# A change to a kernel

A Trainium2 kernel in raw Bass. Each change is traced through the code before it is run; then its result is given, and at the end why.

## The inputs

From the reference program:

~~~python
D_MODEL = 1024
BATCH = 1
SEQ = 512
DEPTH = 1
N_META = 16
BLOCK = 128
PAD = BLOCK - N_META
CHUNK = 64
HG_HEADS = D_MODEL // 128
HG_DK = 128
HG_DV = 128
HG_KDIM = HG_HEADS * HG_DK
HG_WIDTH = HG_HEADS * HG_DV
DA_HEADS = D_MODEL // 128
DA_D = 64
DA_WIDTH = DA_HEADS * 2 * DA_D
ROPE_DIM = DA_D // 4
ROPE_THETA = 500000.0
EPS = 1e-6
PROJ_SIZES = (HG_KDIM, HG_KDIM, HG_WIDTH, HG_WIDTH,
              DA_WIDTH, DA_WIDTH, DA_WIDTH, DA_WIDTH, D_MODEL, D_MODEL)
PROJ_WIDTH = sum(PROJ_SIZES)
kernel_name = "hgrn2_diffattn_gated_hybrid"
_drawn_inputs = setup_inputs
def setup_inputs(seed: int = 0) -> dict:
    key = jax.random.key(seed)
    ks = jax.random.split(key, 14)
    f32 = jnp.float32
    nrm = lambda k, shape, s: jax.random.normal(k, shape, f32) * s
    return {
        "x": nrm(ks[0], (BATCH, SEQ, D_MODEL), 1.0),
        "meta_tokens": nrm(ks[1], (N_META, D_MODEL), 1.0),
        "norm_g": 1.0 + nrm(ks[2], (DEPTH, D_MODEL), 0.02),
        "w_in": nrm(ks[3], (DEPTH, D_MODEL, PROJ_WIDTH), D_MODEL ** -0.5),
        "hg_lb_logits": nrm(ks[4], (DEPTH + 1, HG_KDIM), 0.5),
        "hg_norm_g": 1.0 + nrm(ks[5], (DEPTH, HG_DV), 0.02),
        "da_lambda": nrm(ks[6], (DEPTH, 4, DA_D), 0.1),
        "da_norm_g": 1.0 + nrm(ks[7], (DEPTH, 2 * DA_D), 0.02),
        "w_branch_a": nrm(ks[8], (DEPTH, HG_WIDTH, D_MODEL), HG_WIDTH ** -0.5),
        "w_branch_b": nrm(ks[9], (DEPTH, DA_WIDTH, D_MODEL), DA_WIDTH ** -0.5),
        "w_out": nrm(ks[10], (DEPTH, D_MODEL, D_MODEL), D_MODEL ** -0.5),
        "final_g": 1.0 + nrm(ks[11], (D_MODEL,), 0.02),
    }
def setup_inputs(seed=0):
    import zlib
    import numpy as np
    out = dict(_drawn_inputs(seed))
    spreads = {}
    factors = {'norm_g': 3.44, 'hg_norm_g': 8.0, 'da_norm_g': 8.0, 'final_g': 2.827}
    for name, (base, spread) in spreads.items():
        noise = np.random.default_rng([zlib.crc32(name.encode()), seed]).standard_normal(out[name].shape)
        drawn = base * np.exp(spread * noise) if base else spread * noise
        out[name] = __import__('jax').numpy.asarray(drawn.astype(out[name].dtype))
    for name, factor in factors.items():
        out[name] = (out[name] * factor).astype(out[name].dtype)
    return out
~~~

## The kernel

This version passes the check below. Parts that the changes do not touch are left out, as marked.

~~~python
from dataclasses import dataclass
import numpy as np
import concourse.bass as bass
from concourse import mybir
F32 = mybir.dt.float32
F32R = mybir.dt.float32r
BF16 = mybir.dt.bfloat16
U8 = mybir.dt.uint8
ALU = mybir.AluOpType
ACT = mybir.ActivationFunctionType
AX = mybir.AxisListType
P = 128
D = 1024
SEQ = 512
META = 16
TOK = META + SEQ
KT = D // P
HEADS = D // P
CH = SEQ // P
NT = CH + 1
EPS = 1e-6
LAM_INIT = 0.2
DA_D = 64
SCALE = DA_D ** -0.5
ROPE_DIM = DA_D // 4
ROPE_THETA = 500000.0
NEG = -1e30
HUGE = 3e38
LEVELS = [1 << i for i in range(7)]
SCRATCH = 4096
X_ORDER = (0, 1, CH, 2, 3)
HQ, HF, HI, HZ, AQ, AK, AV, AZ, GA, GB = (i * D for i in range(10))
UNIT = 1024
BLK = 512
SLOTS = 7
UNIT_SLOTS = 4
SLOT_OF = (0, 2, 3, 1)
SETS = 2
UNITS = 4
PARTS = 7
PAIRS = ((HI, HZ), (AV, AZ), (HF, HQ), (AK, AQ))
PAIRS_A_HEAD = len(PAIRS)
PART_ORDER = (0, 1, 4, 5, 3, 6, 2)
T_ORDER = (1, 5, 2, 4)
BY_VECTOR = (0, 1, 5, 6)
BY_DMA = (3, 2, 4)
FIRST = 2 * UNITS
UNITS_END = FIRST + 2 * UNITS
GATES = KT - 2
HEAD_PAIRS = PAIRS_A_HEAD * HEADS - 2
ALL_PAIRS = HEAD_PAIRS + GATES
B0 = UNITS_END + PARTS * ALL_PAIRS + 1
OPENED = 2 * UNITS
LOWS_OPENED = UNITS + 1
ORDER = [(d, 0) for d in range(4)] + [(d, 1) for d in range(4)] + [(d, j) for d in range(4, KT) for j in range(2)]
BRANCH_UNITS = len(ORDER)
# ... lines 57 to 62 stand in the diff
AT_STEPS = ["s0", "s1", "values", "t0", "s2", "a0", "t1", "a1", "t2", "s3", "a2", "t3", "a3", "turn"]
HG, AT = len(HG_STEPS), len(AT_STEPS)
FIRST_HG_AT = dict(zip(HG_STEPS, (2, 6, 10, 14, 17, 20, 23, 27, 29, 31, 35, 51)))
FIRST_AT_AT = dict(zip(AT_STEPS, (16, 16, 28, 31, 32, 34, 34, 36, 37, 40, 43, 48, 50, 57)))
HG_AT = dict(zip(HG_STEPS, (2, 7, 11, 14, 18, 22, 25, 28, 30, 33, 35, 52)))
AT_AT = dict(zip(AT_STEPS, (27, 27, 28, 33, 33, 35, 35, 37, 37, 39, 42, 46, 48, 55)))
@dataclass(frozen=True)
class Pair:
    q: object
    set: int
    loads: object
    gate: int = 0
    fours: object = 0
    adds: object = 0
def pair_of(h, p):
    q, loads = PAIRS_A_HEAD * h - 2 + p, 2 * h + 2 + p // 2
    if p % PAIRS_A_HEAD == PAIRS_A_HEAD - 1:
        return Pair(q, p % 2, loads, 0, h + 1 + p // PAIRS_A_HEAD)
    return Pair(q, p % 2, loads, 0, 0, (PAIRS_A_HEAD - 1) * h + p - 1)
def gate_pair(n):
    return Pair(HEAD_PAIRS + n, n % 2, 2 * HEADS + 2 + n // 2, n, HEADS + n + 1)
def constants():
    ident = np.eye(P, dtype=np.float32)
    q, k = np.arange(P)[:, None], np.arange(P)[None, :]
    bias = np.zeros((P, SEQ), np.float32)
    bias[:, SEQ - P:] = np.where(k <= q, np.float32(0), np.float32(NEG))
    masks = np.zeros((P, len(LEVELS), 2, 2, P // 2), np.uint8)
    s = np.arange(P)[:, None]
    j = np.arange(P // 2)[None, :]
    for i, m in enumerate(LEVELS):
        for back in range(2):
            t = (j // m) * 2 * m + m * (1 - back) + j % m
            masks[:, i, back, :, :] = ((s // (2 * m) == t // (2 * m)) & ((s // m) % 2 == back))[:, None, :]
    half = ROPE_DIM // 2
    inv = np.float32(ROPE_THETA) ** (-np.arange(half, dtype=np.float32) * np.float32(2.0) / np.float32(ROPE_DIM))
    ang = np.arange(TOK, dtype=np.float32)[None, :] * inv.astype(np.float32)[:, None]
    cos, sin = np.cos(ang), np.sin(ang)
    rope = np.zeros((P, 2, TOK), np.float32)
# ... lines 101 to 105 left out
def build(nc, x, meta_tokens, norm_g, w_in, lb_logits, hg_norm_g, da_lambda, da_norm_g,
# ... lines 107 to 120 left out
    w_hi, o = at("w_hi", [P, UNIT_SLOTS, UNIT], F32R, o)
    w_lo, o = at("w_lo", [P, UNIT_SLOTS, UNIT], F32R, o)
    region_o = o
    x_in, o2 = at("x_in", [P, NT, D], F32, region_o)
    g_in, o2 = at("g_in", [P, D], F32, o2)
    x_sq, o2 = at("x_sq", [P, D], F32, o2)
# ... lines 127 to 131 left out
    y_out, o3 = at("y_out", [P, CH, D], F32, region_o)
    y_sq, o3 = at("y_sq", [P, SEQ], F32, o3)
# ... lines 134 to 175 left out
    g_fin, o2 = at("g_fin", [P, D], F32, region_h)
# ... lines 177 to 181 left out
    m_hi, o2 = at("m_hi", [P, KT, SEQ], F32R, base)
    m_lo, o2 = at("m_lo", [P, KT, SEQ], F32R, o2)
    ob_hi, o2 = at("ob_hi", [P, KT, SEQ], F32R, base + 33792)
    x_res, o2 = at("x_res", [P, CH, D], F32, o2)
# ... lines 186 to 192 left out
    ss, ms, rstd, half_neg, ss2 = (cols(NT) for _ in range(5))
    nb, l_1, l_2, e_l = (cols(CH) for _ in range(4))
    nb_meta, r_2, c_2 = cols(2), cols(1), cols(1)
    ps = nc.alloc_psum_tensor("ps", [P, 8, 512], F32)
    def bank(i):
        return ps[:, i, :]
# ... lines 199 to 207 left out
    left_stored, right_stored = sem("left_stored"), sem("right_stored")
# ... lines 209 to 247 left out
    o_done, o_taken, o_sq, o_half, o_gained, o_ms, o_rstd, y_left, y_right = (sem(n) for n in (
        "o_done", "o_taken", "o_sq", "o_half", "o_gained", "o_ms", "o_rstd", "y_left", "y_right"))
# ... lines 250 to 274 left out
    def unit_hi(act, r, loads, slot, free, negate=False):
# ... lines 276 to 278 left out
        act.activation(w_hi[:, slot, :], raw_at(r), ACT.Copy).then_inc(hi_ready, 1)
        if negate:
            act.activation(w_lo[:, slot, :], raw_at(r), ACT.Copy, scale=-1.0).then_inc(unit_neg, 1)
    def unit_lo(eng, n, r, slot, ready):
        eng.wait_ge(hi_ready, n)
        eng.tensor_tensor(w_lo[:, slot, :], raw_at(r), w_hi[:, slot, :].bitcast(F32), ALU.subtract).then_inc(ready, 1)
    def part_hi(act, pr, *js):
        for j in js:
# ... lines 287 to 299 left out
            act.activation(part_at(w_hi, j), part_src(pr, j), ACT.Copy).then_inc(pair_hi[j], 1)
            if by_dma(pr, j):
                act.activation(part_at(w_lo, j), part_src(pr, j), ACT.Copy, scale=-1.0).then_inc(part_neg[j], 1)
    def part_lo(dve, pr, *js):
        for j in js:
            dve.wait_ge(pair_hi[j], pr.q + 1)
            dve.tensor_tensor(part_at(w_lo, j), part_src(pr, j), part_at(w_hi, j).bitcast(F32), ALU.subtract) \
                .then_inc(pair_lo[j], 1)
    def sum_2(dve, pr):
# ... lines 309 to 312 left out
        dve.tensor_tensor(a_11, w_sum[:, pr.set, :], a_11, ALU.add).then_inc(sum2_made, 1)
    def sum_4(dve, pr):
# ... lines 315 to 317 left out
        dve.tensor_tensor(a_1[:, BLK:], a_1[:, 0:BLK], a_1[:, BLK:], ALU.add).then_inc(sum4_made, 1)
    def walk(t, at_e, *dims):
        return bass.AP(t.tensor, t.offset + at_e, [list(t.ap[0])] + [list(d) for d in dims])
    HALF = SEQ // 2
# ... lines 322 to 342 left out
    with block:
        @block.sync
        def _(sp):
# ... lines 346 to 379 left out
            for i in range(CH):
                sp.dma_start(x_in[:, i, :], x[i * P:(i + 1) * P, :]).then_inc(x_loaded[i], 16)
                if i == 0:
                    sp.dma_start(g_in[:, :], norm_g.to_broadcast([P, D])).then_inc(norm_in, 16)
# ... lines 384 to 401 left out
            columns(0, HZ, 1)
            sp.wait_ge(lo_ready, 3)
            columns(0, AV, 2)
            sp.wait_ge(lo_ready, 4)
            columns(0, AZ, 3)
            sp.wait_ge(lo_ready, LOWS_OPENED)
            sp.wait_ge(unit_added[0], 16)
            sp.sem_inc(slot_free, 1)
            load_set(pair_of(0, 2), 1, PAIRS[2])
            sp.wait_ge(unit_added[1], 16)
            sp.wait_ge(unit_added[2], 16)
            sp.sem_inc(slot_free, 1)
            load_set(pair_of(0, 3), 1, PAIRS[3])
            with sp.Fori(0, HEADS - 2) as i:
                loads_of_head(i + 1, False)
            loads_of_head(HEADS - 1, True)
            for n in range(GATES):
                before = gate_pair(n - 2) if n >= 2 else pair_of(HEADS - 1, n + 2)
                load_pair(gate_pair(n), before, n + 2, (GA, GB))
            sp.dma_start(g_fin[:, :], final_g.rearrange("(a n) -> a n", a=1).to_broadcast([P, D])) \
                .then_inc(xres_loaded, 16)
            for u, (d, j) in enumerate(ORDER):
                if u < 4:
                    before = gate_pair(GATES - 2 + u // 2)
                    sp.wait_ge(pair_lo[6], before.q + 1)
                    if u % 2 == 1:
                        sp.wait_ge(*low_done(before, 2))
                        sp.wait_ge(*low_done(before, 4))
                else:
                    sp.wait_ge(lo_ready, LOWS_OPENED + u - 3)
                load(u % 4, (w_branch_a, w_branch_b)[j][d:d + 1, :, :])
            for half in range(2):
                for c in range(4):
                    u = BRANCH_UNITS + 4 * half + c
                    sp.wait_ge(lo_ready, LOWS_OPENED + u - 3)
                    load(u % 4, w_out[4 * half + c:4 * half + c + 1, :, :])
                if half == 0:
                    for i in range(CH):
# ... lines 440 to 446 stand in the diff
        def _(pool):
            pool.memset(half_neg, -0.5).then_inc(g_pre, 1)
            for tail in (pT[:, CH, :], v_b[:, CH, :], v_a[:, CH, :], k_tok[:, CH - 1, :]):
                pool.memset(tail, 0.0).then_inc(g_pre, 1)
            pool.wait_ge(g_pre, 1)
            for n, i in enumerate(X_ORDER):
                m = P if i < CH else META
                pool.wait_ge(x_ms, n + 1)
                pool.tensor_tensor(rstd[0:m, i:i + 1], ms[0:m, i:i + 1], half_neg[0:m, 0:1], ALU.pow) \
                    .then_inc(x_rstd, 1)
            def add_unit(n, r, slot):
                pool.wait_ge(unit_neg, n + 1)
                pool.sem_inc(adds_begun, 1)
                pool.dma_start(w_lo[:, slot, :], raw_at(r), accum_op=ALU.add).then_inc(unit_added[n], 16)
            def add_s3(pr):
                r = 2 * pr.set
                pool.wait_ge(w_loaded[r], 16 * pr.loads)
                pool.wait_ge(w_loaded[r + 1], 16 * pr.loads)
                pool.sem_inc(adds_begun, 1)
                pool.dma_start(raw_at(r + 1)[:, 0:BLK], raw_at(r)[:, 0:BLK], accum_op=ALU.add) \
                    .then_inc(s3_added[pr.set], 16)
            def add_s1(pr):
                pool.wait_ge(base_loaded[pr.set], sets_done(pr))
                pool.wait_ge(late_loaded[pr.set], sets_done(pr))
                pool.sem_inc(adds_begun, 1)
                pool.dma_start(w_sum[:, pr.set, :], raw_at(2 * pr.set + 1)[:, BLK:], accum_op=ALU.add) \
                    .then_inc(s1_added[pr.set], 16)
            def add_part(pr, j):
                pool.wait_ge(part_neg[j], pr.adds if j == 4 else pr.q + 1)
                pool.sem_inc(adds_begun, 1)
                pool.dma_start(part_at(w_lo, j), part_src(pr, j), accum_op=ALU.add).then_inc(part_added[j], 16)
            def rstd_pow(n):
                pool.wait_ge(ms_ready, n)
                pool.tensor_tensor(rstd[:, 0:CH], ms[:, 0:CH], half_neg[:, 0:CH], ALU.pow).then_inc(rstd_ready, 1)
            def head(h):
                p_0, p_1_, p_2, p_3 = (pair_of(h, p) for p in range(PAIRS_A_HEAD))
                for pr, after, ahead in ((p_0, p_1_, p_2), (p_1_, p_2, p_3)):
                    add_part(pr, 4)
# ... lines 485 to 524 left out
            for t in range(CH):
                pool.wait_ge(o_ms, t + 1)
                pool.tensor_tensor(rstd[:, t:t + 1], ms[:, t:t + 1], half_neg[:, 0:1], ALU.pow).then_inc(o_rstd, 1)
        @block.tensor
        def _(pe):
            def three(dst, w, rhs, start, stop):
                pe.matmul(dst, w[0], rhs[0], start=start, stop=False, skip_group_check=True)
                pe.matmul(dst, w[0], rhs[1], start=False, stop=False, skip_group_check=True)
                return pe.matmul(dst, w[1], rhs[0], start=False, stop=stop, skip_group_check=True)
# ... lines 534 to 559 left out
            def recurrent_in(s, b, k):
                if b:
                    return tuple(backwards(a, k) for a in (uT_hi, uT_lo))
                return tuple(a[:, k, META if s == 1 else 0:META + HALF] for a in (uT_hi, uT_lo))
            def section(s, slot, ks):
                for k in ks:
                    w = tuple(a[:, slot, k * P:(k + 1) * P] for a in (w_hi, w_lo))
                    if s in (0, 1, 4):
                        for b in range(2):
                            last = three(recurrent_out(s, b), w, recurrent_in(s, b, k), k == 0 and (s, b) != (1, 1),
                                         k == KT - 1)
                    elif s % 2 == 0:
                        for b in range(2):
                            rhs = tuple(a[:, k, b * (TOK // 2):(b + 1) * (TOK // 2)] for a in (uT_hi, uT_lo))
                            last = three(PAIR[:, b, :], w, rhs, k == 0, k == KT - 1)
                    else:
                        rhs = tuple(a[:, k, META:TOK] for a in (uT_hi, uT_lo))
                        last = three(bank(2), w, rhs, k == 0, k == KT - 1)
# ... lines 578 to 593 left out
            def part(pr, j, half, meta):
# ... lines 595 to 609 left out
                for k in (2 * half, 2 * half + 1):
                    if j in (0, 3):
                        dst = bank(0)[:, from_:META + HALF]
                        rhs = tuple(a[:, (0 if j == 0 else KT // 2) + k, from_:META + HALF] for a in (uT_hi, uT_lo))
                    elif j == 6:
                        dst = bank(2)[:, 0:HALF]
                        rhs = tuple(a[:, KT // 2 + k, META + HALF:TOK] for a in (uT_hi, uT_lo))
                    else:
                        dst = bank(2)[:, 0:HALF] if j == 1 else chain_of(pr)
                        rhs = tuple(a[:, T_ORDER.index(j), k, :] for a in (t_hi, t_lo))
                    w = tuple(part_at(a, j)[:, k * P:(k + 1) * P] for a in (w_hi, w_lo))
                    last = three(dst, w, rhs, j in (0, 1) and k == 0, k == KT // 2 - 1)
# ... lines 622 to 638 left out
            def half_section(s, half):
                pe.wait_ge(lo_ready, s + 1)
                pe.wait_ge(u_ready_lo, (3, NT)[half])
                for k in range(KT):
                    last = three(recurrent_out(s, half), tuple(a[:, s + 3 & 3, k * P:(k + 1) * P] for a in (w_hi, w_lo)),
# ... lines 644 to 849 left out
            for u, (d, j) in enumerate(ORDER):
                if u == 0:
                    pe.wait_ge(c21_taken, ALL_PAIRS - 1)
                elif u == 1:
                    pe.wait_ge(c11_taken, ALL_PAIRS)
                elif u == 2:
                    pe.wait_ge(c12_out, ALL_PAIRS)
                elif u == 3:
                    pe.wait_ge(c21_taken, ALL_PAIRS)
                elif (d, j) == (0, 1):
                    pe.wait_ge(oalo_ready, 8)
                if d >= 4:
                    pe.wait_ge(y_taken, 2 * (d - 4) + j + 1)
                pe.wait_ge(lo_ready, LOWS_OPENED + u + 1)
                for k in range(KT):
                    w = tuple(a[:, SLOT_OF[u % 4], k * P:(k + 1) * P] for a in (w_hi, w_lo))
                    last = three(bank(Y_BANKS[j][d % 4]), w, tuple(a[:, k, :] for a in branches[j]), k == 0, k == KT - 1)
                last.then_inc(w_used, 2)
                if u == 0:
                    for half in range(2):
                        part(gate_pair(GATES - 1), 4, half, False)
            pe.wait_ge(y_taken, 2 * KT - 4)
            def project(j, c, t):
                for k in range(2):
                    mt = tuple(a[:, 2 * c + k, t * P:(t + 1) * P] for a in (m_hi, m_lo))
                    ws = tuple(a[:, SLOT_OF[c], 512 * k:512 * (k + 1)] for a in (w_hi, w_lo))
                    last = three(bank(OUT_BANKS[j][t]), mt, ws, c == 0 and k == 0, c == 3 and k == 1)
                return last
            for c in range(4):
                pe.wait_ge(lo_ready, LOWS_OPENED + BRANCH_UNITS + c + 1)
                pe.wait_ge(mlo_ready, 2 * c + 2)
                for t in range(CH):
                    last = project(0, c, t)
                    if c == 3 and t < CH - 1:
                        last.then_inc(o_done, 1)
                last.then_inc(w_used, 2)
            pe.wait_ge(y_taken, 2 * KT)
            for t in range(CH):
# ... lines 888 to 894 stand in the diff
            act.dma_start(ident[:, :], c_ident).then_inc(ident_in, 16)
            act.dma_start(x_in[0:META, CH, :], meta_tokens).then_inc(meta_in, 16)
            act.wait_ge(g_pre, 1)
            act.activation(warm, half_neg, ACT.Square)
            act.sem_inc(og_ready, 2)
            act.sem_inc(hg_done, HG)
            act.sem_inc(at_done, AT)
            act.sem_inc(gate_ready, 2)
            def square_x(n):
                i = X_ORDER[n]
                m = P if i < CH else META
                act.wait_ge(*((x_loaded[i], 16) if i < CH else (meta_in, 16)))
                if n > 0:
                    act.wait_ge(x_squared, n)
                act.activation(x_sq[0:m, :], x_in[0:m, i, :], ACT.Square, accum_out=ss[0:m, i:i + 1]) \
                    .then_inc(x_squared, 1)
            def turned_x(n):
                i = X_ORDER[n]
                act.wait_ge(x_turned, n + 1)
                if i == CH:
                    act.activation(uT_hi[:, :, 0:META], bank(3)[:, 0:KT * META].rearrange("p (k t) -> p k t", k=KT),
                                   ACT.Copy).then_inc(u_ready_hi, 1)
                    return
                for g in range(2):
                    ins = act.activation(uT_hi[:, 4 * g:4 * g + 4, META + i * P:META + (i + 1) * P],
                                         bank(4 + 2 * (i % 2) + g).rearrange("p (k t) -> p k t", k=4), ACT.Copy)
                ins.then_inc(u_ready_hi, 1)
            square_x(0)
            square_x(1)
            square_x(2)
            turned_x(0)
            square_x(3)
            turned_x(1)
            unit_hi(act, 0, 1, 3, None)
            turned_x(2)
            square_x(4)
            turned_x(3)
# ... lines 932 to 940 left out
            def first_take(s):
                act.wait_ge(w_used, 2 * s + 2)
                if s == 0:
                    act.activation(kk[:, 0:META], ps[:, 0, 0:META], ACT.Tanh, scale=0.5)
                    act.activation(pair(kk[:, META:]), ps[:, 0:2, META:META + HALF], ACT.Tanh, scale=0.5) \
# ... lines 946 to 948 left out
                elif s == 1:
                    act.activation(q_1[:, :, 0:P], bank(2).rearrange("p (c t) -> p c t", c=CH), ACT.Copy) \
                        .then_inc(sec_taken, 1)
                elif s == 2:
                    act.activation(pair(kT[:, :]), PAIR, ACT.Copy).then_inc(sec_taken, 1)
                else:
                    act.activation(qT[:, :], bank(2), ACT.Copy).then_inc(sec_taken, 1)
            def take_first(s):
                act.wait_ge(w_used, FIRST + 2 * (s - 4) + 2)
                if s == 4:
                    act.activation(vT_a[:, 0:META], ps[:, 0, 0:META], ACT.Copy)
                    act.activation(pair(vT_a[:, META:]), ps[:, 0:2, META:META + HALF], ACT.Copy).then_inc(sec_taken, 1)
                elif s == 6:
                    act.activation(pair(vT_b[:, :]), PAIR, ACT.Copy).then_inc(sec_taken, 1)
                else:
                    act.wait_ge(gate_ready, 2 if s == 5 else 3)
                    act.activation(th_z[:, :], bank(2), ACT.Tanh, scale=0.5).then_inc(th_ready, 1)
            def t_high(i, sum_, n):
                act.wait_ge(sum_, n)
                act.activation(t_hi[:, i, :, :], t_raw[:, i, :, :], ACT.Copy).then_inc(t_hi_ready, 1)
# ... lines 969 to 978 left out
            def save_p1(pr):
                act.wait_ge(w_used, used(pr, 1))
                act.wait_ge(c22_out, pr.q)
                act.activation(p_1[:, :], bank(2)[:, 0:HALF], ACT.Copy).then_inc(p1_saved, 1)
            def save_p50(pr):
                act.wait_ge(w_used, used(pr, 5))
                act.wait_ge(c12_out, pr.q)
                act.activation(p_50[:, :], chain_of(pr), ACT.Copy).then_inc(p50_saved, 1)
            def seed(pr, normed=None):
# ... lines 988 to 992 left out
                act.activation(chain_of(pr), bank(0)[:, META:META + HALF], ACT.Copy, scale=-1.0) \
                    .then_inc(seeded, 1)
            def gate_11(d, pr):
                act.wait_ge(w_used, used(pr, 3))
                act.activation(gates_at(d)[0][:, 0:HALF], bank(0)[:, META:META + HALF], ACT.Tanh, scale=0.5) \
                    .then_inc(c11_taken, 1)
            def gate_21(d, pr):
                act.wait_ge(w_used, used(pr, 4))
                act.activation(gates_at(d)[1][:, 0:HALF], chain_of(pr), ACT.Tanh, scale=0.5) \
                    .then_inc(c21_taken, 1)
            def gate_rest(d, pr):
# ... lines 1004 to 1006 left out
                act.activation(g_b[:, HALF:], g_b[:, HALF:], ACT.Tanh, scale=0.5)
                act.activation(g_a[:, HALF:], g_a[:, HALF:], ACT.Tanh, scale=0.5).then_inc(g_tanh, 1)
            def f_of(h):
                hcol = bass.ds(h, 1)
                act.activation(f[:, :], kk[:, :], ACT.Identity, scale=f_mul[:, hcol], bias=f_add[:, hcol])
                act.activation(kk[:, :], kk[:, :], ACT.Identity, scale=f_neg[:, hcol], bias=f_mul[:, hcol]) \
                    .then_inc(f_ready, 1)
            def square(h, branch, b, done, step):
                act.wait_ge(done, step)
                act.activation(sq[:, :, :].rearrange("p c d -> p (c d)"), bank(b), ACT.Square) \
                    .then_inc(o_squared, 1)
            def norm(h, branch, b):
# ... lines 1019 to 1021 left out
                for c in range(CH):
                    ins = act.activation(on[:, c, :], bank(b)[:, c * P:(c + 1) * P], ACT.Copy, scale=rstd[:, c:c + 1])
                ins.then_inc(on_ready, 1)
            def exps(h, b):
                act.wait_ge(nb_ready, 4 * h + b + 1)
                n = n_keys(b)
                for comp in range(2):
                    e, at_nb = (e1, e2)[comp][:, b % 2, 0:n], 2 * (b % 2) + comp
                    act.activation(e, e, ACT.Exp, bias=nb[:, at_nb:at_nb + 1], scale=-1.0,
                                   accum_out=(l_1, l_2)[comp][:, b:b + 1]).then_inc(exp_done, 1)
            def probs_out(h, b):
                act.wait_ge(at_done, atn(h, f"t{b}"))
                if b == 0:
                    act.activation(v_b[0:META, CH, :], bank(B_T)[0:META, 256:256 + P], ACT.Copy)
                act.activation(pT[:, 0:b + 1, :].rearrange("p j q -> p (j q)"), bank(B_T)[:, 0:(b + 1) * P], ACT.Copy)
                act.activation(pT[0:META, CH, :], bank(B_T if b < CH - 1 else B_A)[0:META, 3 * P:], ACT.Copy) \
                    .then_inc(pT_ready, 1)
            def values_out(h, b, v, done, step, ready):
                act.wait_ge(done, step)
                act.activation(v[:, 0:CH, :].rearrange("p c d -> p (c d)"), bank(b), ACT.Copy).then_inc(ready, 1)
            def rotated_hi(h, n):
                act.wait_ge(rotated, 2 * h + n + 1)
                act.activation((kT_hi, qT_hi)[n][:, :], (kT, qT)[n][:, :], ACT.Copy).then_inc(rothi_ready, 1)
            def c_11(h, p, last):
# ... lines 1046 to 1048 left out
                if p == 0:
                    act.wait_ge(hg_done, hg(h - 1, "values"))
                    act.activation(vT_a[:, 0:META + HALF], src, ACT.Copy).then_inc(c11_taken, 1)
                elif p == 1:
                    act.wait_ge(at_done, atn(h - 1, "t0"))
                    act.activation(vT_b[:, 0:META + HALF], src, ACT.Copy).then_inc(c11_taken, 1)
                elif p == 2:
# ... lines 1056 to 1058 left out
                    else:
                        act.activation(kk[:, 0:META + HALF], src, ACT.Tanh, scale=0.5).then_inc(c11_taken, 1)
                else:
# ... lines 1062 to 1064 left out
                    else:
                        act.activation(kT[:, 0:META + HALF], src, ACT.Copy).then_inc(c11_taken, 1)
            def c_21(h, p, last):
# ... lines 1068 to 1070 left out
                if p < 2:
                    act.wait_ge(og_ready, 2 * h + 1 + p)
                    act.activation((gate_a, gate_b)[p][:, 0:HALF], src, ACT.Copy).then_inc(c21_taken, 1)
                elif last:
                    gate_21(p - 2, pr)
                elif p == 2:
                    act.activation(q_1[:, 0:CH // 2, 0:P], src.rearrange("p (c t) -> p c t", t=P), ACT.Copy) \
                        .then_inc(c21_taken, 1)
                else:
                    act.activation(qT[:, 0:HALF], src, ACT.Copy).then_inc(c21_taken, 1)
            def tanh_z(h, branch):
# ... lines 1082 to 1085 left out
                act.activation(th_z[:, :], (gate_a, gate_b)[branch][:, :], ACT.Tanh, scale=0.5).then_inc(th_ready, 1)
            def keys_out(h):
                act.wait_ge(hg_done, hg(h, "keys"))
                act.activation(k_tok[:, 0:CH - 1, :].rearrange("p c d -> p (c d)"), bank(B_A)[:, 0:(CH - 1) * P],
                               ACT.Copy)
                act.activation(k_tok[0:META, CH - 1, :], bank(B_A)[0:META, (CH - 1) * P:], ACT.Copy) \
                    .then_inc(ktok_ready, 1)
            def k_rest(h):
                act.wait_ge(c12_out, pair_of(h, 2).q + 1)
                act.wait_ge(c11_taken, pair_of(h, 2).q + 1)
                act.activation(kk[:, META + HALF:], kk[:, META + HALF:], ACT.Tanh, scale=0.5).then_inc(k_tanh, 1)
# ... lines 1097 to 1226 left out
            def branch_hi(u):
                raw = u % 4
                loads = gate_pair(GATES - 1).loads + 1 + u // 4
                if u < UNIT_SLOTS:
                    free = B0 + 2 if u == 3 else UNITS_END + PARTS * (ALL_PAIRS - 1) + min(2 * SLOT_OF[u] + 2, PARTS)
                else:
                    free = B0 + 2 * (u - UNIT_SLOTS) + 2
                unit_hi(act, raw, loads, SLOT_OF[raw], free)
            def split_hi(branch, e):
                hi, full = ((oa_hi, oa), (ob_hi, ob))[branch]
                act.activation(hi[:, 2 * e:2 * e + 2, :], full[:, 2 * e:2 * e + 2, :], ACT.Copy).then_inc(oahi_ready, 1)
# ... lines 1238 to 1256 left out
                    branch_hi(0)
                gate_rest(n + 1, before)
                gate_11(n + 2, pr)
                if more:
                    part_hi(act, more, 3)
                    if n < 4:
                        act.wait_ge(og_ready, 2 * HEADS + 2)
                        split_hi(0, n)
                    part_hi(act, more, 2)
                else:
                    for u in (1, 2):
                        branch_hi(u)
            gate_21(KT - 1, gate_pair(GATES - 1))
            gate_rest(KT - 1, gate_pair(GATES - 1))
            branch_hi(3)
            for e in range(4):
                split_hi(1, e)
            def merge_hi(d):
                act.wait_ge(m_sum, d + 1)
                act.activation(m_hi[:, d, :], t_m[:, 0, :], ACT.Copy, scale=0.5).then_inc(mhi_ready, 1)
            for u, (d, j) in enumerate(ORDER):
                branch_hi(u + 4)
                if j == 1:
                    merge_hi(d)
            for u in range(BRANCH_UNITS + 4, ALL_UNITS):
                branch_hi(u)
            def square_out(j, t):
                act.wait_ge(o_taken, CH * j + t + 1)
                if j + t > 0:
                    act.wait_ge(o_sq, CH * j + t)
                act.activation(y_sq[:, :], y_out[:, t, 512 * j:512 * (j + 1)], ACT.Square,
                               accum_out=(ss, ss2)[j][:, t:t + 1]).then_inc(o_sq, 1)
            def finish_left(t):
                act.wait_ge(o_gained, t + 1)
                act.wait_ge(o_rstd, t + 1)
                act.activation(y_out[:, t, 0:512], y_out[:, t, 0:512], ACT.Copy, scale=rstd[:, t:t + 1]) \
                    .then_inc(y_left, 1)
                act.wait_ge(y_left, t + 1)
# ... lines 1295 to 1303 stand in the diff
            def pre(ins):
                own[0] += 1
                ins.then_inc(v_pre, 1)
                return own[0]
            def norm_x(n):
                i = X_ORDER[n]
                m = P if i < CH else META
                dve.wait_ge(x_rstd, n + 1)
                if n == 0:
                    dve.wait_ge(norm_in, 16)
                    for half, ready in enumerate((x_half, x_normed)):
                        part = x_in[:, i, 512 * half:512 * (half + 1)]
                        dve.scalar_tensor_tensor(part, part, rstd[:, i:i + 1], g_in[:, 512 * half:512 * (half + 1)],
                                                 ALU.mult, ALU.mult).then_inc(ready, 1)
                    return
                dve.scalar_tensor_tensor(x_in[0:m, i, :], x_in[0:m, i, :], rstd[0:m, i:i + 1], g_in[0:m, :],
                                         ALU.mult, ALU.mult).then_inc(x_normed, 1)
            def mean_x(n):
                i = X_ORDER[n]
                m = P if i < CH else META
                dve.wait_ge(x_squared, n + 1)
                dve.tensor_scalar(ms[0:m, i:i + 1], ss[0:m, i:i + 1], 1.0 / D, EPS, ALU.mult, ALU.add) \
                    .then_inc(x_ms, 1)
            def turned_x(n):
                i = X_ORDER[n]
                dve.wait_ge(u_ready_hi, n + 1)
                if i == CH:
                    dve.tensor_tensor(uT_lo[:, :, 0:META], bank(3)[:, 0:KT * META].rearrange("p (k t) -> p k t", k=KT),
                                      uT_hi[:, :, 0:META].bitcast(F32), ALU.subtract).then_inc(u_ready_lo, 1)
                    return
                for g in range(2):
                    lo, hi = (a[:, 4 * g:4 * g + 4, META + i * P:META + (i + 1) * P] for a in (uT_lo, uT_hi))
                    ins = dve.tensor_tensor(lo, bank(4 + 2 * (i % 2) + g).rearrange("p (k t) -> p k t", k=4),
                                            hi.bitcast(F32), ALU.subtract)
                ins.then_inc(u_ready_lo, 1)
            mean_x(0)
            norm_x(0)
            mean_x(1)
# ... lines 1342 to 1359 left out
            pre(dve.tensor_tensor(lam_pr[:, :, :], lam_in[:, 0:4:2, :], lam_in[:, 1:4:2, :], ALU.mult))
            dve.wait_ge(v_pre, 2)
            pre(dve.tensor_reduce(lam2, lam_pr[:, :, :], AX.X, ALU.add))
# ... lines 1363 to 1366 left out
            pre(dve.tensor_scalar(gain_a, lbt[:, 2 * HEADS:2 * HEADS + 1], 0.5, None, ALU.mult))
            pre(dve.tensor_scalar(gain_b, lbt[:, 2 * HEADS + 1:2 * HEADS + 2], 0.5 * (1.0 - LAM_INIT), None, ALU.mult))
# ... lines 1369 to 1374 left out
            n = pre(dve.tensor_tensor(e_1, e_0, e_1, ALU.add))
# ... lines 1376 to 1378 left out
            n = pre(dve.tensor_tensor(e_1, e_0, e_m, ALU.mult))
            dve.wait_ge(v_pre, n)
            pre(dve.tensor_scalar(f_mul, e_1, -0.5, 0.5, ALU.mult, ALU.add))
            n = pre(dve.tensor_scalar(f_neg, e_1, 0.5, -0.5, ALU.mult, ALU.add))
            dve.wait_ge(v_pre, n)
            n = pre(dve.tensor_tensor(f_add, e_1, f_mul, ALU.add))
# ... lines 1385 to 1393 left out
            dve.tensor_tensor(t1, t1, uT_lo[:, k_1, half_1].bitcast(F32), ALU.add).then_inc(t1_sum, 1)
# ... lines 1395 to 1403 left out
            def opening(h, mark, chain):
                if isinstance(h, int) and h == 0:
                    dve.wait_ge(k_tanh, 1)
                    dve.wait_ge(sec_taken, 2)
                    dve.tensor_scalar(f[:, :], kk[:, :], f_mul[:, 0:1], f_add[:, 0:1], ALU.mult, ALU.add)
                    chain(dve.tensor_scalar(kk[:, :], kk[:, :], f_neg[:, 0:1], f_mul[:, 0:1], ALU.mult, ALU.add))
# ... lines 1410 to 1415 left out
                dve.tensor_tensor(q_1[:, :, P:].rearrange("p (r i) t -> p r i t", r=2), odd,
                                  walk(f[:, META:], 1, (HALF - 1, 2), (P, 2), (2, P // 2)), ALU.mult).then_inc(k_ready, 1)
                mark(dve.tensor_tensor_scan(to_end[:, META - 2::-1], f[:, META - 1:0:-1], f[:, META - 1:0:-1], 1.0,
                                            ALU.mult, ALU.bypass))
                mark(dve.tensor_tensor(qq[:, :].rearrange("p (c t) -> p c t", c=CH), q_1[:, :, 0:P],
                                       f[:, META:].rearrange("p (c t) -> p c t", c=CH), ALU.mult))
# ... lines 1422 to 1431 left out
            dve.tensor_tensor(t2, uT_hi[:, k_2, half_2].bitcast(F32), t1, ALU.add).then_inc(t2_sum, 1)
            dve.wait_ge(t2_sum, 1)
            dve.tensor_tensor(t2, t2, uT_lo[:, k_2, half_2].bitcast(F32), ALU.add).then_inc(t2_sum, 1)
# ... lines 1435 to 1443 left out
            def t4_lo():
                dve.wait_ge(t4_sum, 1)
                dve.tensor_tensor(t4, t4, uT_lo[:, k_2, half_1].bitcast(F32), ALU.add).then_inc(t4_sum, 1)
# ... lines 1447 to 1449 left out
            def t3_add():
                dve.wait_ge(t3_sum, 1)
                dve.tensor_tensor(t3, t3, uT_lo[:, k_1, half_2].bitcast(F32), ALU.add).then_inc(t3_sum, 1)
# ... lines 1453 to 1470 left out
            def head(h, last):
# ... lines 1472 to 1513 left out
                def gate(branch):
# ... lines 1515 to 1518 left out
                    dve.scalar_tensor_tensor(g, th_z[:, :], 1.0, z, ALU.add, ALU.mult).then_inc(gate_ready, 1)
                first_products = ps[:, B_S:B_S + 2, 0:384].rearrange("p b (c t) -> p b c t", c=2)
                def next_level(m, taken=None):
# ... lines 1522 to 1530 left out
                    if m == LEVELS[-1]:
                        dve.tensor_tensor(k_of, k_of, after, ALU.mult)
                        dve.tensor_tensor(q_of, q_of, ahead, ALU.mult).then_inc(lvl_ready, 1)
                    else:
                        mark(dve.tensor_tensor(k_of, k_of, after, ALU.mult))
                        dve.tensor_tensor(q_of, q_of, ahead, ALU.mult)
# ... lines 1537 to 1539 left out
                    if m == 1:
                        chain(dve.tensor_tensor(
                            aa[:, :, :].rearrange("p (r i) t -> p r i t", r=2), first_products[:, :, :, 0:P],
                            walk(ident[:, :], 0, (0, 2), (0, 2), (1, P)), ALU.mult))
                    if m > 1 and taken != 0:
                        dve.wait_ge(lvl_taken, 7 * h + LEVELS.index(m))
                    mark(dve.tensor_tensor(t_of[2 * m], tk[:, :, 0], tk[:, :, 1], ALU.mult))
# ... lines 1547 to 1564 left out
                def norm_sum(branch):
                    if branch == 1:
                        mark(dve.scalar_tensor_tensor(e_l, l_1, EPS, l_1, ALU.mult, ALU.mult))
                    dve.wait_ge(o_squared, 2 * h + branch + 1)
                    chain(dve.tensor_reduce(ss[:, 0:CH], sq[:, :, :], AX.X, ALU.add))
                    if branch == 0:
                        dve.tensor_scalar(ms[:, 0:CH], ss[:, 0:CH], 1.0 / P, EPS, ALU.mult, ALU.add) \
                            .then_inc(ms_ready, 1)
                    else:
                        dve.scalar_tensor_tensor(ms[:, 0:CH], ss[:, 0:CH], 1.0 / P, e_l, ALU.mult, ALU.add) \
                            .then_inc(ms_ready, 1)
                def gated(branch):
# ... lines 1577 to 1579 left out
                    dve.scalar_tensor_tensor(out_h, bank((B_S, B_T)[branch]), (gain_a, gain_b)[branch],
                                             (gate_a, gate_b)[branch][:, :], ALU.mult, ALU.mult) \
# ... lines 1582 to 1585 left out
                def turn_pairs(t, lo):
                    n = t.shape[1]
                    chained()
                    dve.tensor_tensor(t, t, rope[:, 0, lo:lo + n], ALU.mult)
                    mark(dve.tensor_tensor(shuf[:, 0:n], shuf[:, 0:n], rope[:, 1, lo:lo + n], ALU.mult))
                def add_pairs(t):
                    chained()
                    return dve.tensor_tensor(t, t, shuf[:, 0:t.shape[1]], ALU.add)
# ... lines 1594 to 1597 left out
                def masked(b):
# ... lines 1599 to 1604 left out
                    if b == CH - 1:
                        for comp in range(2):
                            first[comp] = nb_meta[:, comp:comp + 1]
                            mark(dve.tensor_tensor_reduce(
                                e[comp][:, 0:META], bank(B_T)[:, comp * META:(comp + 1) * META], bias[:, 0:META],
                                -SCALE, HUGE, ALU.add, ALU.min, first[comp]))
                        chained()
                        dve.sem_inc(scores_seen, 1)
                    for comp in range(2):
                        at_nb = 2 * (b % 2) + comp
                        ins = dve.tensor_tensor_reduce(
                            e[comp][:, at_k:n], bank(B_S + comp)[:, s_from(b):s_from(b) + m], bias[:, SEQ - m:], -SCALE, first[comp],
                            ALU.add, ALU.min, nb[:, at_nb:at_nb + 1])
                    ins.then_inc(nb_ready, 1)
                def probs(b):
# ... lines 1620 to 1623 left out
                    chain(dve.scalar_tensor_tensor(c_2, l_1[:, b:b + 1], neg_lam, r_2, ALU.mult, ALU.mult))
                    dve.scalar_tensor_tensor(p1, p2, c_2, p1, ALU.mult, ALU.add).then_inc(p_ready, 1)
                p_0, p_1_, p_2, p_3 = (pair_of(h, p) for p in range(PAIRS_A_HEAD))
                p_4 = pair_of(h + 1, 0)
                def key_meta():
                    chained()
                    dve.tensor_tensor(kk[:, 0:META - 1], kk[:, 0:META - 1], to_end[:, 0:META - 1], ALU.mult)
# ... lines 1631 to 1633 left out
                def states():
                    dve.wait_ge(hg_done, hg(h, "sums"))
                    chain(dve.tensor_copy(st[:, 0, :], bank(B_A)[:, 0:P]))
                    for c in range(CH - 1):
                        ins = dve.scalar_tensor_tensor(st[:, c + 1, :], st[:, c, :], t_of[128][:, c:c + 1],
                                                       bank(B_A)[:, (c + 1) * P:(c + 2) * P], ALU.mult, ALU.add)
# ... lines 1640 to 1804 left out
            def branch_lo(u):
                unit_lo(dve, OPENED + u + 1, u % 4, SLOT_OF[u % 4], lo_ready)
# ... lines 1807 to 1840 left out
            def merge(d):
# ... lines 1842 to 1844 left out
                for b in range(2):
# ... lines 1846 to 1849 left out
                    dve.scalar_tensor_tensor(t_m[:, b, :], gates_at(d)[b], 1.0, bank(Y_BANKS[b][d % 4]),
                                             ALU.add, ALU.mult).then_inc(y_taken, 1)
                dve.wait_ge(y_taken, 2 * d + 2)
                dve.tensor_tensor(t_m[:, 0, :], t_m[:, 0, :], t_m[:, 1, :], ALU.add).then_inc(m_sum, 1)
            def merge_lo(d):
                dve.wait_ge(mhi_ready, d + 1)
                dve.scalar_tensor_tensor(m_lo[:, d, :], t_m[:, 0, :], 0.5, m_hi[:, d, :].bitcast(F32),
                                         ALU.mult, ALU.subtract).then_inc(mlo_ready, 1)
            for u, (d, j) in enumerate(ORDER):
                branch_lo(u + 4)
                if j == 1:
                    merge(d)
                    merge_lo(d)
            for u in range(BRANCH_UNITS + 4, ALL_UNITS):
                branch_lo(u)
            dve.wait_ge(xres_loaded, 16 * (CH + 1))
            def add_x(j, t):
                if (j, t) == (0, CH - 1):
                    dve.wait_ge(w_used, B0 + 2 * (BRANCH_UNITS + 4))
                else:
                    dve.wait_ge(o_done, t + 1 if j == 0 else CH + t)
                dve.tensor_tensor(y_out[:, t, 512 * j:512 * (j + 1)], bank(OUT_BANKS[j][t]),
                                  x_res[:, t, 512 * j:512 * (j + 1)], ALU.add).then_inc(o_taken, 1)
            def gain_left(t):
                dve.wait_ge(o_sq, t + 1)
                dve.tensor_scalar(ss[:, t:t + 1], ss[:, t:t + 1], 1.0 / D, EPS, ALU.mult, ALU.add) \
                    .then_inc(o_half, 1)
                dve.tensor_tensor(y_out[:, t, 0:512], y_out[:, t, 0:512], g_fin[:, 0:512], ALU.mult) \
                    .then_inc(o_gained, 1)
            def mean(t):
                dve.wait_ge(o_half, t + 1)
                dve.wait_ge(o_sq, CH + t + 1)
                dve.scalar_tensor_tensor(ms[:, t:t + 1], ss2[:, t:t + 1], 1.0 / D, ss[:, t:t + 1], ALU.mult,
                                         ALU.add).then_inc(o_ms, 1)
            def finish_right(t):
                dve.wait_ge(o_rstd, t + 1)
                dve.scalar_tensor_tensor(y_out[:, t, 512:], y_out[:, t, 512:], rstd[:, t:t + 1], g_fin[:, 512:],
                                         ALU.mult, ALU.mult).then_inc(y_right, 1)
            for t in range(CH):
# ... lines 1889 to 1898 stand in the diff
    import concourse.bacc as bacc
    from concourse.bass_utils import run_bass_kernel_spmd as run
    nc = bacc.Bacc("TRN2", target_bir_lowering=False, num_devices=1, dynamic_dma_scratch_size=SCRATCH)
    arrays, args = {}, []
    laid = {n: np.ascontiguousarray(inputs[n]) for n in _INS}
    for n in ("w_in", "w_branch_a", "w_branch_b"):
        w = laid[n].reshape(KT, P, -1, P)
        laid[n] = np.ascontiguousarray(w.transpose(2, 1, 0, 3)).reshape(-1, P, D)
    laid["w_out"] = np.ascontiguousarray(laid["w_out"].reshape(4, 2, P, 2, 512).transpose(3, 0, 2, 1, 4)).reshape(8, P, D)
    laid.update(constants())
    for name, a in laid.items():
        arrays[f"in_{name}"] = a
        args.append(nc.dram_tensor(f"in_{name}", a.shape, mybir.dt.from_np(a.dtype), kind="ExternalInput").ap())
    args.append(nc.dram_tensor("out_0", (1, SEQ, D), F32, kind="ExternalOutput").ap())
    build(nc, *args)
    r = run(nc, [arrays], core_ids=[0])
    return r.results[0]["out_0"]
~~~

## The check

Each version is built for the chip and then run in the instruction-level simulator with its race detector on. The run must end, and the outputs must be finite and agree with the reference within bounds. A version can fail by a data race, a semaphore race, a deadlock, NaN or inf, wrong values, a read of memory that it has not written, or a refusal by the build. The simulator fills memory that was never written with NaN and refuses most reads of bytes that still belong to an earlier tile. The race detector takes semaphore waits and drains, with what follows from them, as order. Queue order serves between TensorE's matmuls and transposes, except in the row-tile case below; on another engine it does not order a compute instruction's write after an earlier compute instruction's read, whatever the distance. It also counts as data races, when nothing orders them, two engines on one PSUM bank and 32-partition quadrant, reads included; two matmuls from different row tiles of one tiling mode into one bank and quadrant; and two Pool instructions in which different Q7 cores both read or both write the same 16 partitions, the cores being counted from each operand's start partition. A wait on an engine's compute instruction covers its earlier compute instructions. Most reads of SBUF or PSUM bytes last written under another tensor's name are refused, padding included.

## Change 1, to the kernel above

~~~diff
--- before.py
+++ after.py
@@ -57,6 +57,8 @@
 ALL_UNITS = BRANCH_UNITS + 8
 Y_BANKS = ((1, 0, 2, 3), (4, 5, 6, 7))
 OUT_BANKS = ((1, 4, 0, 5), (2, 6, 3, 7))
+LAST_BANKS = (7, 5)
+LAST = 416
 SLOTS_FIRST = 8 * UNITS + 4 * PARTS - 2
 SLOTS_A_HEAD = 2 * PARTS * PAIRS_A_HEAD
 HG_STEPS = ["l1", "l2", "l4", "l8", "l16", "l32", "l64", "keys", "values", "sums", "out", "turn"]
@@ -440,7 +442,8 @@
                         sp.dma_start(x_res[:, i, :], x[i * P:(i + 1) * P, :]).then_inc(xres_loaded, 16)
             for i in range(CH):
                 sp.wait_ge(y_right, i + 1)
-                sp.dma_start(out[i * P:(i + 1) * P, 512:], y_out[:, i, 512:]).then_inc(right_stored, 16)
+                at_n = 512 if i < CH - 1 else LAST
+                sp.dma_start(out[i * P:(i + 1) * P, at_n:], y_out[:, i, at_n:]).then_inc(right_stored, 16)
             sp.wait_ge(left_stored, 16 * CH)
             sp.wait_ge(right_stored, 16 * CH)
         @block.gpsimd
@@ -888,7 +891,17 @@
                 for c in range(4):
                     if t == 0:
                         pe.wait_ge(lo_ready, LOWS_OPENED + BRANCH_UNITS + 4 + c + 1)
-                    last = project(1, c, t)
+                    if t < CH - 1:
+                        last = project(1, c, t)
+                if t < CH - 1:
+                    last.then_inc(o_done, 1)
+            pe.wait_ge(o_taken, CH)
+            for q in range(2):
+                for k in range(KT):
+                    mt = tuple(a[:, k, (CH - 1) * P:CH * P] for a in (m_hi, m_lo))
+                    ws = tuple(a[:, SLOT_OF[k // 2], 512 * (k % 2) + HALF * q:512 * (k % 2) + HALF * (q + 1)]
+                               for a in (w_hi, w_lo))
+                    last = three(bank(LAST_BANKS[q])[:, 0:HALF], mt, ws, k == 0, k == KT - 1)
                 last.then_inc(o_done, 1)
         @block.scalar
         def _(act):
@@ -1295,9 +1308,20 @@
                 act.dma_start(out[t * P:(t + 1) * P, 0:512], y_out[:, t, 0:512]).then_inc(left_stored, 16)
             for t in range(CH):
                 square_out(0, t)
-            for t in range(CH):
+            for t in range(CH - 1):
                 square_out(1, t)
                 finish_left(t)
+            for q in range(2):
+                act.wait_ge(o_taken, 2 * CH + q)
+                act.wait_ge(o_sq, 2 * CH + q - 1)
+                act.activation(y_sq[:, 0:HALF], y_out[:, CH - 1, 512 + HALF * q:512 + HALF * (q + 1)], ACT.Square,
+                               accum_out=ss2[:, CH - 1 + q:CH + q]).then_inc(o_sq, 1)
+            act.wait_ge(o_gained, CH)
+            act.wait_ge(o_rstd, CH)
+            act.activation(y_out[:, CH - 1, 0:LAST], y_out[:, CH - 1, 0:LAST], ACT.Copy, scale=rstd[:, CH - 1:CH]) \
+                .then_inc(y_left, 1)
+            act.wait_ge(y_left, CH)
+            act.dma_start(out[(CH - 1) * P:, 0:LAST], y_out[:, CH - 1, 0:LAST]).then_inc(left_stored, 16)
         @block.vector
         def _(dve):
             own = [0]
@@ -1889,10 +1913,29 @@
                 add_x(0, t)
             for t in range(CH):
                 gain_left(t)
-            for t in range(CH):
+            for t in range(CH - 1):
                 add_x(1, t)
                 mean(t)
                 finish_right(t)
+            def last_half(q):
+                return y_out[:, CH - 1, 512 + HALF * q:512 + HALF * (q + 1)]
+            def last_gain(q):
+                dve.wait_ge(o_sq, 2 * CH + q)
+                dve.tensor_tensor(last_half(q), last_half(q), g_fin[:, 512 + HALF * q:512 + HALF * (q + 1)], ALU.mult) \
+                    .then_inc(o_gained, 1)
+            for q in range(2):
+                dve.wait_ge(o_done, 2 * CH - 2 + q)
+                dve.tensor_tensor(last_half(q), bank(LAST_BANKS[q])[:, 0:HALF],
+                                  x_res[:, CH - 1, 512 + HALF * q:512 + HALF * (q + 1)], ALU.add).then_inc(o_taken, 1)
+                dve.wait_ge(o_sq, 2 * CH + q)
+                dve.wait_ge(o_half, CH + q)
+                dve.scalar_tensor_tensor((ss, ms)[q][:, CH - 1:CH], ss2[:, CH - 1 + q:CH + q], 1.0 / D,
+                                         ss[:, CH - 1:CH], ALU.mult, ALU.add).then_inc((o_half, o_ms)[q], 1)
+                last_gain(q)
+            dve.wait_ge(o_gained, CH + 2)
+            dve.wait_ge(o_rstd, CH)
+            dve.tensor_scalar(y_out[:, CH - 1, LAST:], y_out[:, CH - 1, LAST:], rstd[:, CH - 1:CH], None, ALU.mult) \
+                .then_inc(y_right, 1)
 _INS = ["x", "meta_tokens", "norm_g", "w_in", "hg_lb_logits", "hg_norm_g", "da_lambda", "da_norm_g",
         "w_branch_a", "w_branch_b", "w_out", "final_g"]
 def kernel(**inputs):
~~~

### Trace

1. Hunks in the diff's order.
- Constants: `LAST_BANKS = (7, 5)` and `LAST = 416` are added.
- sync: the right store of tile 3 now covers columns 416..1023.
- tensor: the second output pass runs `project(1, c, t)` for t = 0..2 only. It then waits `o_taken >= CH` and runs two 256-column halves of tile 3 into banks 7 and 5, each ending with an `o_done` increment.
- scalar: `square_out(1, t)` and `finish_left(t)` run for t = 0..2. Two half squares write `ss2` columns 3 and 4, then columns 0:416 are scaled and stored.
- vector: `add_x(1, t)`, `mean` and `finish_right` run for t = 0..2. Two half adds, two sums into `ss` and `ms`, two gain multiplies and one final scale of 416: follow.

2. Shapes and weights. Are the half operands the right ones? For k = 0 the weights are slot SLOT_OF[0], columns 256q..256q+255. For k = 5 they are SLOT_OF[2], columns 512+256q onward. For k = 7 they are SLOT_OF[3], columns 512+256q onward. `project` uses `m_hi[:, 2 * c + k]` with slot SLOT_OF[c] and columns `512 * k:512 * (k + 1)`, the same pairing with c = k//2. The output is [128, 256] in one bank, started at k == 0 and stopped at k == 7. The moving operand is weight columns, as before. This is sound.

3. Can PE write banks 7 and 5 yet? Bank 7 is Y_BANKS[1][3], last read by `merge(7)`, whose increments reach `y_taken` 16. PE has waited for `2 * KT` = 16. Bank 5 is OUT_BANKS[0][3], read by `add_x(0, 3)`, the fourth `o_taken` increment, and `pe.wait_ge(o_taken, CH)` covers it. That add depends on `w_used` from the first pass, already issued, so the wait forms no cycle. The second-pass banks for t = 0..2 are 2, 6, 3, which are disjoint.

4. `o_taken` and `o_sq`. The adds for j = 0 bring `o_taken` to 4, and j = 1 with t = 0..2 to 7. The halves bring 8 and 9. Scalar waits `2 * CH + q` = 8, 9, which match. `o_sq` is 4 after the left squares and 7 after t = 2. Half q waits 7 + q and raises it to 8 + q, and vector waits 8 + q before using `ss2`. The reused `y_sq` is therefore ordered between squares. `ss2` comes from `cols(NT)` with 5 columns, so column 4 exists.

5. `o_half`, `o_ms`, `o_gained`. `gain_left` raises `o_half` to 4. Half 0 waits 4, writes `ss[:, 3]` and makes 5. Half 1 waits 5 and writes `ms[:, 3]`, the fourth `o_ms`, which Pool awaits as `t + 1` = 4. The sum is left/D + EPS + half0/D + half1/D, as it should be. `o_gained` goes 4, 5, 6, and the final scale waits 6. Each gain multiply follows the square that reads the same half, through `o_sq`.

6. The column split at 416. Scalar scales 0:416 and vector scales 416:1024, so neither overlaps the other. Columns 416..511 carry the gain from `gain_left(3)`, and the earlier left square is covered by the later `o_sq` waits. Scalar waits on `y_left` 4 before its store, sync on `y_right` 4. Left stores total 4 × 16 and right stores 4 × 16, so the final waits are met.

7. `o_done`, counted from zero. In the first pass, `if c == 3 and t < CH - 1` increments for t = 0, 1, 2, giving 1, 2, 3. In the second pass, `if t < CH - 1: last.then_inc(o_done, 1)` gives 4, 5, 6. These meet `add_x(1, t)`, which waits CH + t = 4, 5, 6. The closing `last.then_inc(o_done, 1)` is indented inside `for q`, so half 0 gives 7 and half 1 gives 8.

8. Does the vector wait match? It reads `dve.wait_ge(o_done, 2 * CH - 2 + q)`, that is 6 for q = 0 and 7 for q = 1. Value 6 is the end of `project(1, 3, 2)` into bank 3. It says nothing of bank 7. Value 7 is the end of the bank 7 half and says nothing of bank 5. Each wait is one short.

9. Does another wait close this? Before the half 0 add, vector has passed `add_x(1, 2)` on `o_done` 6, `mean(2)` on `o_sq` 7 and `finish_right(2)` on `o_rstd` 3. None descends from a matmul of the last two halves. PE's own wait is on `o_taken` 4, long since met, so PE does not hold off its writes for vector either. Before half 1 reads bank 5, vector has `o_sq` 8, which descends from the half 0 add only. Both directions are open: 24 matmuls write bank 7 while `last_half(0)` may read it, on all four quadrants.

10. What would the run show? The Trainium skill's PSUM page says two engines on one bank and quadrant at once raise a collision and that readers mostly get wrong data. Here the detector finds the unordered write and read whether or not timing happens to separate them. Stale bank 7 holds finite branch sums, so NaN is not the first sign. The waits are lower than the totals, so no hang results, and the `o_done` increments all come from PE in order, so no competing increment meets the wait.

11. Forecast: the low `o_done` thresholds leave the bank 7 read, and then the bank 5 read, unordered against their matmuls on every schedule. Wrong values would be a consequence of the same fault, ranked behind the reported data race. The other counts and buffers close.

Verdict before the run: it fails with a data race (chance of passing: 3 in 100).

### Result

The version failed with a data race.

~~~text
PsumBankConflict: PSUM bank conflict (core 0): DVE READ(ps) and the earlier PE WRITE(ps) both use PSUM bank 7, partitions 0-31, and nothing orders them: the earlier instruction is PE instruction #4753 and engine DVE is only synchronized with PE instructions through #4729.
Prior Instruction I-3784 :  PE Matmult out=[dt.float32@ps_set+3584:[[4096, 128], [1, 256]]] in=[dt.float32r@w_hi_56_set+1536:[[4096, 128], [1, 256]], dt.float32r@m_lo_107_set+3968:[[4096, 128], [1, 128]]] start_tensor_calc=False stop_tensor_calc=True tile_size=(128, 128) tile_position=(0, 0)  update:S[o_done]++1
Current Instruction I-6498 : DVE TensorTensor wait:S[o_done]>=6 out=[dt.float32@y_out_65_set+3584:[[4096, 128], [1, 256]]] in=[dt.float32@ps_set+3584:[[4096, 128], [1, 256]], dt.float32@x_res_109_set+3584:[[4096, 128], [1, 256]]] op=AluOpType.add  update:S[o_taken]++1
~~~

## Trying a fix

Step 8 found it: DVE's `wait:S[o_done]>=6` is the wait for q = 0, one short of the bank 7 half's own increment to 7 on Matmult I-3784. The q = 1 wait of 7 is likewise short of 8, so the repair raises both.

~~~diff
--- before.py
+++ after.py
@@ -1925,5 +1925,5 @@
                     .then_inc(o_gained, 1)
             for q in range(2):
-                dve.wait_ge(o_done, 2 * CH - 2 + q)
+                dve.wait_ge(o_done, 2 * CH - 1 + q)
                 dve.tensor_tensor(last_half(q), bank(LAST_BANKS[q])[:, 0:HALF],
                                   x_res[:, CH - 1, 512 + HALF * q:512 + HALF * (q + 1)], ALU.add).then_inc(o_taken, 1)
~~~

The two waits become 7 and 8, the counts that the last matmuls of banks 7 and 5 make, so each add reads a finished half. Eight is also the total, so both waits are met, and PE's own wait on `o_taken` 4 needs neither half add: no cycle forms. The remaining risk is a second fault in the tail that the first report hid, such as the split at `LAST` or `ss2` column 4; the printed counts close there. Chance of passing: 94 in 100.

The patched version passed the check.

The run confirms that the thresholds 7 and 8 pass the check, with the change's other counts as they were; the patched version was not run on a chip. It cures the fault and gives up no part of the change: each add now waits for its own half, the order its read needs. The second threshold had no failing run of its own, but the same expression sets both.

## Why change 1 failed

The deciding rule is in the message and on the PSUM page of the Trainium skill: two engines on one bank and quadrant need an order, so a reader has to be ordered after its own matmuls, here by a wait for the count that they produce. Before the change, `add_x(1, 3)` waited for `CH + t` = 7, the increment of tile 3's own product. A chip is exposed too: the add could read unfinished sums, and accesses that overlap in time raise a collision, in which readers mostly get wrong data (chip not run).

The trace in hindsight. Steps 7 and 8 decided it, and both hold: they count `o_done` from zero and set the count against the waits. Step 9 then looked for another covering wait and found none; its 24 matmuls equal the message's gap from #4729 to #4753. The failing run settles that bank 7 is met first. The patched version keeps the other counts of steps 3 to 6 and drew no complaint.

To carry over. When a product is split into parts that each signal, recount the semaphore from zero, allowing for increments that earlier loops skip, and check that each reader waits for at least the value its own part produces, or is ordered after that part in another way.
